# A change to a kernel

A Trainium2 kernel in raw Bass. Each change is traced through the code before it is run; then its result is given, and at the end why.

## The inputs

From the reference program:

~~~python
D_MODEL = 1024
BATCH = 1
SEQ = 512
DEPTH = 2
CHUNK = 64
N_MIXERS = 2
S5_GROUP = 16
S5_GROUPS = D_MODEL // S5_GROUP
S5_STATE = 64
S5_DT_MIN = 0.001
S5_DT_MAX = 0.1
S5_LAMBDA_RE_MAX = -1e-4
DA_HEADS = 8
DA_HEAD_DIM = D_MODEL // DA_HEADS // 2
DA_V_DIM = 2 * DA_HEAD_DIM
ROPE_THETA = 10000.0
Q_BLOCK = 128
MAX_POS_OFFSET = 65536
D_FF = 2816
CONV_WIDTH = 3
EPS = 1e-6
N_S5 = (DEPTH + 1) // 2
N_DA = DEPTH // 2
kernel_name = "hybrid_s5_diffattn_convffn_block"
~~~

The reference program's inputs, by name, type and shape:

~~~text
x: float32 [1, 512, 1024]
c: float32 [1, 1024]
positions: int32 [1, 512]
ada_w: float32 [2, 1024, 6144]
ada_b: float32 [2, 6144]
norm_g: float32 [2, 4, 1024]
s5_a_re: float32 [1, 64, 64]
s5_a_im: float32 [1, 64, 64]
s5_log_dt: float32 [1, 64]
s5_b_re: float32 [1, 64, 64, 16]
s5_b_im: float32 [1, 64, 64, 16]
s5_c_re: float32 [1, 64, 16, 64]
s5_c_im: float32 [1, 64, 16, 64]
s5_d: float32 [1, 1024]
s5_w_glu: float32 [1, 1024, 2048]
da_w_qkv: float32 [1, 1024, 3072]
da_w_o: float32 [1, 1024, 1024]
da_lq1: float32 [1, 64]
da_lk1: float32 [1, 64]
da_lq2: float32 [1, 64]
da_lk2: float32 [1, 64]
da_subln_g: float32 [1, 128]
ffn_w_in: float32 [2, 1024, 5632]
ffn_conv_w: float32 [2, 3, 5632]
ffn_conv_b: float32 [2, 5632]
ffn_w_out: float32 [2, 2816, 1024]
~~~

## The kernel

This version passes the check below. Parts that the changes do not touch are left out, as marked.

~~~python
import math
from contextlib import ExitStack
from functools import partial
import numpy as np
import concourse.bass as bass
from concourse import mybir
F32 = mybir.dt.float32
F32R = mybir.dt.float32r
I32 = mybir.dt.int32
ALU = mybir.AluOpType
ACT = mybir.ActivationFunctionType
AXX = mybir.AxisListType.X
P = 128
D = 1024
SEQ = 512
KT = D // P
UNIT = 2048
DFF = 2816
JT = DFF // P
EPS = 1e-6
CG = 16
GROUPS = D // CG
PAIRS = GROUPS // 2
BL = 8
NB = SEQ // BL
OCTS = 4
PO = PAIRS // OCTS
LAM_MAX = -1e-4
HEADS = 8
HD = 64
QT = SEQ // P
LAMBDA_INIT = 0.8 - 0.6 * math.exp(-0.3)
ROPE_THETA = 10000.0
MASKED = -1e30
N_GLU, N_FIN, N_FOUT, N_V, N_QK, N_WO = KT, JT, 12, 4, HEADS, 4
U_GLU = 0
U_FIN = (N_GLU, N_GLU + N_FIN + N_FOUT + N_V + N_QK + N_WO)
U_FOUT = (U_FIN[0] + N_FIN, U_FIN[1] + N_FIN)
U_V = U_FOUT[0] + N_FOUT
U_QK = U_V + N_V
U_WO = U_QK + N_QK
N_UNITS = U_FOUT[1] + N_FOUT
N_ADA_PE = KT
N_ADA0 = 5
THIRD = UNIT // P
FOUT_K = 4
TWO_PI = 2.0 * math.pi
PI_A = 6.28125
PI_B = float(np.float32(round((TWO_PI - PI_A) * 2.0 ** 19) / 2.0 ** 19))
PI_C = float(np.float32(TWO_PI - PI_A - PI_B))
PI_CLAMP = float(np.nextafter(np.float32(math.pi), np.float32(0)))
ROUND = 1.5 * 2.0 ** 23
HEAD_STEPS = 13
RSQRT_MAGIC = float(0x5F3759DF)
def build(nc, a, out_t):
    ctx = ExitStack()
    with ctx:
        base = [nc.sbuf_base]
        def at(name, shape, dt, offset):
            return nc.alloc_sbuf_tensor_at(name, shape, dt, offset=offset)
        def place(nbytes):
            o = (base[0] + 31) // 32 * 32
            base[0] = o + nbytes
            return o
        def sb(name, shape, dt=F32):
            n = int(np.prod(shape[1:])) * 4
            return at(name, shape, dt, place(n))
        def sem(name):
            return ctx.enter_context(nc.semaphore(name))
        raw_at = place(2 * UNIT * 4)
        raw = at("raw", [P, 2, UNIT], F32, raw_at)
        w_at = place(4 * UNIT * 4)
        whi = at("whi", [P, 2, UNIT], F32R, w_at)
        wlo = at("wlo", [P, 2, UNIT], F32R, w_at + 2 * UNIT * 4)
        x_at = place(KT * SEQ * 4)
        x = at("x", [P, KT, SEQ], F32, x_at)
        h_at = place(2 * KT * SEQ * 4)
        hhi = at("hhi", [P, KT, SEQ], F32R, h_at)
        hlo = at("hlo", [P, KT, SEQ], F32R, h_at + KT * SEQ * 4)
        big_at = place(2 * JT * SEQ * 4)
        wx = at("wx", [P, 2, UNIT], F32R, h_at)
        ghi = at("ghi", [P, JT, SEQ], F32R, big_at)
        glo = at("glo", [P, JT, SEQ], F32R, big_at + JT * SEQ * 4)
        y_late = at("y_late", [P, KT, SEQ], F32, h_at + KT * SEQ * 4)
        y_glu = at("y_glu", [P, KT, SEQ], F32, big_at)
        ada_ring = at("ada_ring", [P, 2, UNIT], F32, big_at + (JT - 8) * SEQ * 4)
        ada_acc = at("ada_acc", [P, 2, UNIT], F32, big_at + (2 * JT - 8) * SEQ * 4)
        ada0_raw = at("ada0_raw", [P, N_ADA0, UNIT], F32, raw_at)
        mod_row = at("mod_row", [1, UNIT], F32, w_at + 3 * UNIT * 4)
        inb_re = at("inb_re", [P, PAIRS, P], F32, w_at)
        inb_im = at("inb_im", [P, PAIRS, P], F32, w_at + PAIRS * P * 4)
        rot_c = at("rot_c", [P, PAIRS, NB], F32, x_at)
        rot_s = at("rot_s", [P, PAIRS, NB], F32, x_at + PAIRS * NB * 4)
        lb_re = at("lb_re", [P, PAIRS, BL, CG], F32, h_at)
        lb_im = at("lb_im", [P, PAIRS, BL, CG], F32, h_at + PAIRS * BL * CG * 4)
        o = big_at
        u = at("u", [P, GROUPS, NB], F32, o); o += GROUPS * NB * 4
        cl_re = at("cl_re", [P, PAIRS, BL + 1, CG], F32, o); o += PAIRS * (BL + 1) * CG * 4
        cl_im = at("cl_im", [P, PAIRS, BL + 1, CG], F32, o); o += PAIRS * (BL + 1) * CG * 4
        toep, kpad, bd = [], None, []
        for i in range(2):
            toep.append(at(f"toep{i}", [P, 2 * PO, BL * CG], F32, o))
            if i == 0:
                bd = [at("bd_re", [P, PAIRS, 2 * CG], F32, o),
                      at("bd_im", [P, PAIRS, 2 * CG], F32, o + PAIRS * 2 * CG * 4)]
            else:
                kpad = at("kpad", [P, KT, (2 * BL - 1) * CG], F32, o)
            o += 2 * PO * BL * CG * 4
        pw_re = at("pw_re", [P, BL + 1, PAIRS], F32, o)
        pw_im = at("pw_im", [P, BL + 1, PAIRS], F32, o + (BL + 1) * PAIRS * 4)
        v_re = at("v_re", [P, PO * NB], F32, o); o += PO * NB * 4
        v_ni = at("v_ni", [P, PO * NB], F32, o); o += PO * NB * 4
        bc_par = at("bc_par", [P, 4, PAIRS, CG], F32, o)
        hx = []
        for i in range(2):
            hx.append(at(f"hx{i}", [P, 2, PO, NB + 1], F32, o)); o += 2 * PO * (NB + 1) * 4
        bb = at("bb", [P, 2, PAIRS, CG], F32, o)
        z = at("z", [P, BL, PO, CG], F32, o); o += BL * PO * CG * 4
        decay = at("decay", [P, PO, NB], F32, o); o += PO * NB * 4
        sel16 = at("sel16", [P, BL, CG], F32, o); o += P * 4
        blk16 = at("blk16", [P, KT, CG], F32, o); o += P * 4
        assert o <= big_at + 2 * JT * SEQ * 4
        o = big_at
        cosb = at("cosb", [P, SEQ], F32, o); o += SEQ * 4
        sinb = at("sinb", [P, SEQ], F32, o); o += SEQ * 4
        v_sb = at("v_sb", [P, QT, D], F32, o); o += QT * D * 4
        ohi = at("ohi", [P, HEADS, SEQ], F32R, o); o += HEADS * SEQ * 4
        olo = at("olo", [P, HEADS, SEQ], F32R, o); o += HEADS * SEQ * 4
        qk = at("qk", [P, 2, 2, SEQ], F32, o); o += 4 * SEQ * 4
        qk_sw = at("qk_sw", [P, 2, SEQ], F32, o); o += 2 * SEQ * 4
        prob = at("prob", [P, 2, 2, SEQ], F32, o); o += 4 * SEQ * 4
        att = at("att", [P, 2, SEQ], F32, o); o += 2 * SEQ * 4
        att_t = at("att_t", [P, 2, SEQ], F32, o); o += 2 * SEQ * 4
        pos_i = at("pos_i", [P, SEQ], I32, o); o += SEQ * 4
        lam_par = at("lam_par", [P, 4 * HD], F32, o); o += 4 * HD * 4
        maskw = at("maskw", [1, 2, P], F32, o); o += 2 * P * 4
        assert o <= big_at + 2 * JT * SEQ * 4
        ca = sb("ca", [P, 2, SEQ])
        cb = sb("cb", [P, 2, SEQ])
        sq = sb("sq", [P, 2, SEQ])
        ssum = sb("ssum", [P, SEQ])
        qk_raw, o_sb = ca, sq[:, 1, :]
        decays = [decay[:], cb[:, 0, :].rearrange("p (g b) -> p g b", b=NB)]
        s5_at = place(2 * SEQ * 4)
        s5s = at("s5s", [P, 32, PAIRS], F32, s5_at)
        diag = at("diag", [P, QT, P], F32, s5_at)
        on = at("on", [P, QT, P], F32, s5_at + SEQ * 4)
        ident = sb("ident", [P, P])
        ones = sb("ones", [P, P])
        modt = sb("modt", [P, 2, 48])
        ada_b = sb("ada_b", [P, 2, 48])
        norm_g = sb("norm_g", [P, 2, 4, KT])
        pre_a = sb("pre_a", [P, 4, KT])
        gate = sb("gate", [P, 4, KT])
        convp = sb("convp", [P, 2, JT, 2, 4])
        cond = sb("cond", [P, 2, KT])
        dskip = sb("dskip", [P, KT])
        col = sb("col", [P, 8])
        nwt = sb("nwt", [P, 4, NB])
        stat = sb("stat", [P, 48])
        gmask = sb("gmask", [P, BL])
        sub_g = sb("sub_g", [P, 1])
        rope_c = sb("rope_c", [P, 2])
        assert base[0] <= nc.sbuf_usable_end, (base[0], nc.sbuf_usable_end)
        psum = ctx.enter_context(nc.psum_tensor("psum", [P, 8, 512], F32))
        krows = nc.dram_tensor("toeplitz_rows", [D, (2 * BL - 1) * CG], F32).ap()
        raw_landed = [sem("raw_landed0"), sem("raw_landed1")]
        split_hi, split_lo, unit_done = sem("split_hi"), sem("split_lo"), sem("unit_done")
        ada0_landed = [sem(f"ada0_landed{i}") for i in range(N_ADA0)]
        ada_landed = [sem("ada_landed0"), sem("ada_landed1")]
        ada_used, ada_added, acc_clear = sem("ada_used"), sem("ada_added"), sem("acc_clear")
        par_in, small_in, u_in, x_in, bc_in = (sem("par_in"), sem("small_in"), sem("u_in"),
                                               sem("x_in"), sem("bc_in"))
        pos_in, lam_in = sem("pos_in"), sem("lam_in")
        out_stored = sem("out_stored")
        dve_step, act_step, pool_step = sem("dve_step"), sem("act_step"), sem("pool_step")
        sel_ready = sem("sel_ready")
        ident_ready, const_ready, cond_ready = (sem("ident_ready"), sem("const_ready"),
                                                sem("cond_ready"))
        tanh_ready, sine_arg, sine_ready = sem("tanh_ready"), sem("sine_arg"), sem("sine_ready")
        tanh_arg = sem("tanh_arg")
        pw_ready, bb_ready, bd_ready = sem("pw_ready"), sem("bb_ready"), sem("bd_ready")
        lb_dve, lb_pool, cl_dve, cl_pool, row0_ready, rot_ready = (
            sem("lb_dve"), sem("lb_pool"), sem("cl_dve"), sem("cl_pool"), sem("row0_ready"),
            sem("rot_ready"))
        row_copied, mod0_psum = sem("row_copied"), sem("mod0_psum")
        u_normed, uab_ready = sem("u_normed"), sem("uab_ready")
        inb_psum, inb_ready = sem("inb_psum"), sem("inb_ready")
        k_psum, k_copied, k_ready, k_stored = (sem("k_psum"), sem("k_copied"), sem("k_ready"),
                                               sem("k_stored"))
        kzero = sem("kzero")
        toep_in = [sem("toep_in0"), sem("toep_in1")]
        usq_ready, usq_added, usum_ready, uvar_psum = (sem("usq_ready"), sem("usq_added"),
                                                       sem("usum_ready"), sem("uvar_psum"))
        mod_psum, mod_ready = sem("mod_psum"), sem("mod_ready")
        umod_rhs, umod_psum, u_ready = sem("umod_rhs"), sem("umod_psum"), sem("u_ready")
        in_psum, in_read, hx_re, hx_im, scanned = (sem("in_psum"), sem("in_read"), sem("hx_re"),
                                                   sem("hx_im"), sem("scanned"))
        y_tile, sqa_ready, yg_ready, sqc_ready = (sem("y_tile"), sem("sqa_ready"), sem("yg_ready"),
                                                  sem("sqc_ready"))
        sum_a, sum_b, sum_c, stat_a, stat_c = (sem("sum_a"), sem("sum_b"), sem("sum_c"),
                                               sem("stat_a"), sem("stat_c"))
        r1_ready, spread1, spread2, row1_psum, row2_psum = (sem("r1_ready"), sem("spread1"), sem("spread2"),
                                                sem("row1_psum"), sem("row2_psum"))
        h_low, half1_hi, half1_lo = sem("h_low"), sem("half1_hi"), sem("half1_lo")
        toep_used, decay_ready = sem("toep_used"), sem("decay_ready")
        y5_psum, z_ready, zt_psum, zt_hi, zt_lo = (sem("y5_psum"), sem("z_ready"),
                                                   sem("zt_psum"), sem("zt_hi"), sem("zt_lo"))
        sig_ready, y_ready = sem("sig_ready"), sem("y_ready")
        sq_ready, sq_added, sq_summed, diag_ready, rs_psum = (
            sem("sq_ready"), sem("sq_added"), sem("sq_summed"), sem("diag_ready"), sem("rs_psum"))
        x_dve, x_pool, gated, t_ready, h_aff, h_hi, h_lo_dve, h_lo_pool = (
            sem("x_dve"), sem("x_pool"), sem("gated"), sem("t_ready"), sem("h_aff"), sem("h_hi"),
            sem("h_lo_dve"), sem("h_lo_pool"))
        tap2, conv_done, gelu_done, g_ready, g_hi, g_lo = (
            sem("tap2"), sem("conv_done"), sem("gelu_done"), sem("g_ready"), sem("g_hi"),
            sem("g_lo"))
        conv_step = sem("conv_step")
        v_copied = sem("v_copied")
        rope_arg, rope_sin, rope_table, lam_exp, lam_arg, lam_ready = (
            sem("rope_arg"), sem("rope_sin"), sem("rope_table"), sem("lam_exp"), sem("lam_arg"),
            sem("lam_ready"))
        raw_copied, swapped, sw_mul, cos_mul, qk_ready = (
            sem("raw_copied"), sem("swapped"), sem("sw_mul"), sem("cos_mul"), sem("qk_ready"))
        half_hi, half_lo, o_copied = sem("half_hi"), sem("half_lo"), sem("o_copied")
        s_psum, nmax_ready, exp_done, att_ready = (sem("s_psum"), sem("nmax_ready"),
                                                   sem("exp_done"), sem("att_ready"))
        mask_ready = sem("mask_ready")
        att_step, smax, hn_step = sem("att_step"), sem("smax"), sem("hn_step")
        rot_init, rot_first, rot_copy = sem("rot_init"), sem("rot_first"), sem("rot_copy")
        attt_psum, attt_copied, o_psum, osq_done = (sem("attt_psum"), sem("attt_copied"),
                                                    sem("o_psum"), sem("osq_done"))
        on_ready, ot_psum, ot_copied, ot_hi, ot_lo = (sem("on_ready"), sem("ot_psum"),
                                                      sem("ot_copied"), sem("ot_hi"),
                                                      sem("ot_lo"))
        def wait(eng, s, n):
            if isinstance(n, int) and n <= 0:
                return
            eng.wait_ge(s, n)
        def pairs(eng, lo, hi, body):
            with eng.Fori(0, (hi - lo) // 2) as i:
                for s in range(2):
                    body(2 * i + (lo + s), s, i + lo // 2)
        def y5_bank(piece):
            return 4 if piece % 2 else 6
        def y_of(r):
            return y_glu if r == 0 else y_late
        def pooled(stat_):
            return 0 if stat_ % 2 else 7 if stat_ == 0 else 4
        def n_added(stat_):
            return sum(pooled(i) for i in range(stat_))
        def n_summed(stat_):
            return KT * stat_ - n_added(stat_)
        POOL_X = ((1, 3, 5), tuple(range(1, KT)), tuple(range(1, KT)), (1, 3, 5))
        def wait_x(eng, r, f):
            before = sum(len(v) for v in POOL_X[:r])
            n = sum(1 for i in POOL_X[r] if i <= f)
            if f in POOL_X[r]:
                eng.wait_ge(x_pool, before + n)
            else:
                eng.wait_ge(x_dve, KT * r - before + f + 1 - n)
        def wait_low(eng, r, f):
            if r:
                eng.wait_ge(h_low, KT * (r - 1) + f + 1)
            else:
                eng.wait_ge(h_lo_pool if f % 2 else h_lo_dve, f // 2 + 1)
        def y_bank(r, f):
            return (0, 1, 2, 3, 4, 5, 0, 1)[f] if r == 2 else (f + 4) % 8
        def wait_y(eng, r, f):
            if r == 2:
                if f % 2:
                    eng.wait_ge(unit_done, U_WO + f // 2 + 1)
                else:
                    eng.wait_ge(y_tile, 6 + f // 2 + 1)
            elif f % 4 == 3:
                eng.wait_ge(unit_done, U_FOUT[r // 2] + 6 * (f // 4) + 6)
            else:
                eng.wait_ge(y_tile, 5 * (r - 1) + 3 * (f // 4) + f % 4 + 1)
        def shift_col(r):
            layer, ffn = (r + 1) // 2, (r + 1) % 2
            return layer, 24 * ffn
        POOL_LB, POOL_CL = (6, 7), (7, 8)
        block = ctx.enter_context(nc.Block())
        @block.sync
        def _(sp):
            sp.dma_start(s5s[:, 0:3, :], a["s5_par"]).then_inc(par_in, 16)
            def load_ada0(n):
                wait(sp, ada_used, n + 1 - N_ADA0)
                sp.dma_start(ada0_raw[:, n % N_ADA0, :], a["ada_w"][n]).then_inc(ada0_landed[n % N_ADA0], 16)
            sp.wait_ge(small_in, 16 * 7)
            load_ada0(0)
            load_ada0(1)
            sp.dma_start(bc_par[:], a["s5_bc"]).then_inc(bc_in, 16)
            sp.dma_start(u[:], a["x_blocks"].rearrange("p (g b) -> p g b", g=GROUPS)).then_inc(u_in, 16)
            for n in range(2, N_ADA_PE):
                load_ada0(n)
            kt = krows.rearrange("(t p) k -> p t k", p=P)
            def store_rows(b):
                sp.wait_ge(k_ready, b + 1)
                sp.dma_start(kt[:, 4 * b:4 * b + 4, :], kpad[:, 4 * b:4 * b + 4, :]).then_inc(k_stored, 16)
                sp.wait_ge(k_stored, 16 * b + 16)
            def load_toeplitz(piece):
                wait(sp, toep_used, piece - 1)
                for s in range(BL):
                    src = krows[2 * PO * CG * piece:2 * PO * CG * (piece + 1), CG * s:CG * s + BL * CG]
                    sp.dma_start(toep[piece % 2][CG * s:CG * (s + 1), :, :],
                                 src.rearrange("(g c) k -> c g k", c=CG)).then_inc(toep_in[piece % 2], 16)
            store_rows(0)
            sp.wait_ge(k_psum, 2)
            load_toeplitz(0)
            store_rows(1)
            load_toeplitz(1)
            sp.wait_ge(ada_used, N_ADA_PE)
            for n in range(2):
                sp.dma_start(raw[:, n, :], a["units"][n]).then_inc(raw_landed[n], 16)
            for piece in range(2, OCTS):
                load_toeplitz(piece)
            sp.wait_ge(hx_re, OCTS)
            sp.wait_ge(hx_im, OCTS)
            sp.dma_start(x[:], a["x_t"].rearrange("(t p) s -> p t s", p=P)).then_inc(x_in, 16)
            def load_unit(n, s, half):
                sp.wait_ge(split_lo, n - 1)
                sp.dma_start(raw[:, s, :], a["units"][n]).then_inc(raw_landed[s], 16)
            def load_ada(m, s):
                wait(sp, ada_added, m - 1)
                sp.dma_start(ada_ring[:, s, :], a["ada_w"][m + N_ADA_PE]).then_inc(ada_landed[s], 16)
            sp.wait_ge(y5_psum, OCTS)
            load_ada(0, 0)
            load_ada(1, 1)
            load_unit(2, 0, None)
            load_unit(3, 1, None)
            def load_both(i, s, half):
                load_ada(2 * i + 4, 0)
                load_unit(i + 4, s, half)
                load_ada(2 * i + 5, 1)
            load_ada(2, 0)
            load_ada(3, 1)
            pairs(sp, 0, N_GLU + 10, load_both)
            pairs(sp, N_GLU + 14, U_V + 2, load_unit)
            sp.wait_ge(unit_done, U_V)
            sp.dma_start(pos_i[:], a["positions"].partition_broadcast(P)).then_inc(pos_in, 16)
            sp.dma_start(lam_par[:], a["lam_par"].partition_broadcast(P)).then_inc(lam_in, 16)
            pairs(sp, U_V + 2, U_QK + 4, load_unit)
            def swap(h, s, half):
                sp.wait_ge(raw_copied, 2 * h + 2)
                if not isinstance(h, int) or h >= 1:
                    sp.wait_ge(qk_ready, 2 * h)
                for q in range(4):
                    sp.dma_start(qk_sw[32 * (q ^ 1):32 * (q ^ 1) + 32, :, :],
                                 qk_raw[32 * q:32 * q + 32, :, :]).then_inc(swapped, 16)
                load_unit(h + (U_QK + 4), s, None)
            swap(0, 0, None)
            swap(1, 1, None)
            pairs(sp, 2, HEADS, swap)
            pairs(sp, U_WO + 4, N_UNITS, load_unit)
            for f in range(KT):
                wait_x(sp, 3, f)
                sp.dma_start(out_t[P * f:P * (f + 1), :], x[:, f, :]).then_inc(out_stored, 16)
            sp.wait_ge(out_stored, 16 * KT)
        @block.gpsimd
        def _(pool):
            steps = [0]
            def link(ins):
                steps[0] += 1
                ins.then_inc(pool_step, 1)
                pool.wait_ge(pool_step, steps[0])
            link(nc.gpsimd.memset(ident[:], 0.0))
            nc.gpsimd.affine_select(out=ident[:], in_=ident[:], compare_op=ALU.not_equal, fill=1.0,
                                    base=0, pattern=[[-1, P]], channel_multiplier=1).then_inc(ident_ready, 1)
            nc.gpsimd.memset(ones[:], 1.0).then_inc(const_ready, 1)
            nc.gpsimd.memset(col[:, 0:1], 1.0 / D).then_inc(const_ready, 1)
            nc.gpsimd.memset(rot_c[:, :, 0], 1.0).then_inc(rot_init, 1)
            nc.gpsimd.memset(rot_s[:, :, 0], 0.0).then_inc(rot_init, 1)
            for q in range(8):
                pool.wait_ge(usq_ready, q + 1)
                if q == 0:
                    nc.gpsimd.tensor_copy(ssum[:], sq[:, 0, :]).then_inc(usq_added, 1)
                else:
                    pool.wait_ge(usq_added, q)
                    nc.gpsimd.tensor_tensor(ssum[:], ssum[:], sq[:, q % 2, :], ALU.add).then_inc(usq_added, 1)
            pool.wait_ge(pw_ready, 1)
            pool.wait_ge(bb_ready, 1)
            ta = cb[:, 0, :].rearrange("p (g c) -> p g c", c=CG)
            tb = cb[:, 1, :].rearrange("p (g c) -> p g c", c=CG)
            def over_c(v):
                return v.unsqueeze(2).broadcast_to([P, PAIRS, CG])
            n_rows = {}
            def complex_rows(dr, di, pr, pi, vr, vi, done):
                nc.gpsimd.tensor_tensor(dr, pr, vr, ALU.mult).then_inc(pool_step, 1)
                nc.gpsimd.tensor_tensor(ta, pi, vi, ALU.mult).then_inc(pool_step, 1)
                nc.gpsimd.tensor_tensor(di, pr, vi, ALU.mult).then_inc(pool_step, 1)
                steps[0] += 3
                link(nc.gpsimd.tensor_tensor(tb, pi, vr, ALU.mult))
                nc.gpsimd.tensor_tensor(dr, dr, ta, ALU.subtract).then_inc(done, 1)
                nc.gpsimd.tensor_tensor(di, di, tb, ALU.add).then_inc(done, 1)
                n_rows[done] = n_rows.get(done, 0) + 2
                pool.wait_ge(done, n_rows[done])
            for s in POOL_LB:
                pr, pi = over_c(pw_re[:, s, :]), over_c(pw_im[:, s, :])
                complex_rows(lb_re[:, :, s, :], lb_im[:, :, s, :], pr, pi, bb[:, 0], bb[:, 1], lb_pool)
            pool.wait_ge(rot_first, 1)
            pool.wait_ge(rot_init, 2)
            m = 1
            while m < NB:
                n = min(m, NB - 1 - m)
                t = cb[:, :, :].rearrange("p a s -> p (a s)")[:, 0:PAIRS * n].rearrange("p (g b) -> p g b", b=n)
                em_c = rot_c[:, :, m:m + 1].broadcast_to([P, PAIRS, n])
                em_s = rot_s[:, :, m:m + 1].broadcast_to([P, PAIRS, n])
                oc, os = rot_c[:, :, m + 1:m + 1 + n], rot_s[:, :, m + 1:m + 1 + n]
                ic, is_ = rot_c[:, :, 1:1 + n], rot_s[:, :, 1:1 + n]
                if n > 0:
                    link(nc.gpsimd.tensor_tensor(oc, ic, em_c, ALU.mult))
                    link(nc.gpsimd.tensor_tensor(t, is_, em_s, ALU.mult))
                    link(nc.gpsimd.tensor_tensor(oc, oc, t, ALU.subtract))
                    link(nc.gpsimd.tensor_tensor(os, ic, em_s, ALU.mult))
                    link(nc.gpsimd.tensor_tensor(t, is_, em_c, ALU.mult))
                    link(nc.gpsimd.tensor_tensor(os, os, t, ALU.add))
                m *= 2
            nc.gpsimd.memset(col[:, 7:8], 0.0).then_inc(rot_ready, 1)
            for k in POOL_CL:
                complex_rows(cl_re[:, :, k, :], cl_im[:, :, k, :], over_c(pw_re[:, k, :]),
                             over_c(pw_im[:, k, :]), bc_par[:, 2], bc_par[:, 3], cl_pool)
            pool.wait_ge(small_in, 16 * 7)
            pool.wait_ge(sel_ready, 1)
            tk = cb[:, 0, 0:KT * CG].rearrange("p (t c) -> p t c", c=CG)
            link(nc.gpsimd.tensor_tensor(tk, sel16[:, 0:1, :].broadcast_to([P, KT, CG]),
                                         dskip[:].unsqueeze(2).broadcast_to([P, KT, CG]), ALU.mult))
            for b in range(2):
                pool.wait_ge(k_copied, b + 1)
                k0 = kpad[:, 4 * b:4 * b + 4, (BL - 1) * CG:BL * CG]
                nc.gpsimd.tensor_tensor(k0, k0, tk[:, 4 * b:4 * b + 4, :], ALU.add).then_inc(k_ready, 1)
            pool.wait_ge(k_ready, 2)
            for piece in range(OCTS):
                wait(pool, scanned, piece - 1)
                dst, g = decays[piece % 2], slice(PO * piece, PO * piece + PO)
                link(nc.gpsimd.tensor_copy(dst, s5s[:, 18, g].unsqueeze(2).broadcast_to([P, PO, NB])))
                nc.gpsimd.memset(dst[:, :, 0], 0.0).then_inc(decay_ready, 1)
            def add_squares(stat_):
                for f in range(pooled(stat_)):
                    q = KT * stat_ + f
                    pool.wait_ge(sq_ready, q + 1)
                    if f == 0:
                        wait(pool, sq_summed, n_summed(stat_))
                        nc.gpsimd.tensor_copy(ssum[:], sq[:, q % 2, :]).then_inc(sq_added, 1)
                    else:
                        pool.wait_ge(sq_added, n_added(stat_) + f)
                        nc.gpsimd.tensor_tensor(ssum[:], ssum[:], sq[:, q % 2, :], ALU.add).then_inc(sq_added, 1)
            def residual(r):
                for f in POOL_X[r]:
                    pool.wait_ge(gated, KT * r + f + 1)
                    nc.gpsimd.tensor_tensor(x[:, f, :], x[:, f, :], y_of(r)[:, f, :], ALU.add).then_inc(x_pool, 1)
            def odd_low():
                for f in range(1, KT, 2):
                    pool.wait_ge(h_hi, f + 1)
                    nc.gpsimd.tensor_tensor(hlo[:, f, :], cb[:, f // 2 % 2, :], hhi[:, f, :].bitcast(F32),
                                            ALU.subtract).then_inc(h_lo_pool, 1)
            def ffn_low(layer, lo=0, hi=JT):
                def body(j, s, half):
                    pool.wait_ge(gelu_done, j + (layer * JT + 1))
                    pool.wait_ge(conv_done, 2 * j + (2 * layer * JT + 2))
                    nc.gpsimd.tensor_tensor(ca[:, s, :], ca[:, s, :], cb[:, s, :], ALU.mult).then_inc(g_ready, 1)
                    pool.wait_ge(g_hi, j + (layer * JT + 1))
                    nc.gpsimd.tensor_tensor(glo[:, j, :], ca[:, s, :], ghi[:, j, :].bitcast(F32),
                                            ALU.subtract).then_inc(g_lo, 1)
                pairs(pool, lo, hi, body)
            pool.wait_ge(zt_psum, OCTS)
            for i in range(2):
                nc.gpsimd.memset(ada_acc[:, i, :], 0.0).then_inc(acc_clear, 1)
            add_squares(0)
            pool.wait_ge(mod_psum, 2)
            for i in range(2):
                nc.gpsimd.memset(ada_acc[:, i, :], 0.0).then_inc(acc_clear, 1)
            residual(0)
            odd_low()
            ffn_low(0, 0, 6)
            pool.wait_ge(mod_psum, 3)
            nc.gpsimd.memset(ada_acc[:, 0, :], 0.0).then_inc(acc_clear, 1)
            ffn_low(0, 6, JT)
            residual(1)
            nc.gpsimd.memset(maskw[0:1, 0, 0:HD], MASKED).then_inc(mask_ready, 1)
            nc.gpsimd.memset(maskw[0:1, 0, HD:P], 0.0).then_inc(mask_ready, 1)
            nc.gpsimd.memset(maskw[0:1, 1, :], 1.0).then_inc(mask_ready, 1)
            def rope(h, s):
                for i in range(2):
                    pool.wait_ge(raw_copied, 2 * h + (i + 1))
                    if not isinstance(h, int) or h >= 2:
                        pool.wait_ge(s_psum, 4 * h - 4)
                    nc.gpsimd.tensor_tensor(qk[:, s, i, :], qk_raw[:, i, :], cosb[:], ALU.mult).then_inc(cos_mul, 1)
                pool.wait_ge(swapped, 64 * h + 64)
                for i in range(2):
                    nc.gpsimd.tensor_tensor(qk_sw[:, i, :], qk_sw[:, i, :], sinb[:], ALU.mult).then_inc(sw_mul, 1)
                for i in range(2):
                    pool.wait_ge(sw_mul, 2 * h + (i + 1))
                    pool.wait_ge(cos_mul, 2 * h + (i + 1))
                    nc.gpsimd.tensor_tensor(qk[:, s, i, :], qk[:, s, i, :], qk_sw[:, i, :], ALU.add).then_inc(qk_ready, 1)
            def o_low(h, s):
                pool.wait_ge(ot_hi, h + 1)
                nc.gpsimd.tensor_tensor(olo[:, h, :], cb[:, s, :], ohi[:, h, :].bitcast(F32),
                                        ALU.subtract).then_inc(ot_lo, 1)
            pool.sem_inc(ot_lo, 2)
            pool.wait_ge(rope_table, 1)
            for h in range(3):
                rope(h, h % 2)
            def head(h, s, half):
                o_low(h - 4, s)
                rope(h - 1, 1 - s)
            pairs(pool, 4, HEADS, head)
            o_low(HEADS - 4, 0)
            rope(HEADS - 1, 1)
            for h in range(HEADS - 3, HEADS):
                o_low(h, h % 2)
            residual(2)
            ffn_low(1)
            residual(3)
        @block.scalar
        def _(act):
            A = nc.scalar.activation
            for i, (dst, name) in enumerate(((cond[:, 0, :], "c_cols"), (ada_b[:], "ada_b"),
                                             (norm_g[:], "norm_g"), (dskip[:], "d_cols"),
                                             (convp[:], "conv_par"), (sub_g[:], "sub_g"),
                                             (rope_c[:], "rope_c"))):
                act.dma_start(dst, a[name]).then_inc(small_in, 16)
            act.wait_ge(par_in, 16)
            A(s5s[:, 3, :], s5s[:, 2, :], ACT.Tanh, scale=1.0 / 16).then_inc(tanh_ready, 1)
            act.wait_ge(small_in, 16 * 7)
            A(cond[:, 1, :], cond[:, 0, :], ACT.Silu).then_inc(cond_ready, 1)
            act.wait_ge(tanh_arg, 1)
            A(s5s[:, 8, :], s5s[:, 6, :], ACT.Tanh, scale=0.5).then_inc(tanh_ready, 1)
            act.wait_ge(sine_arg, 1)
            A(s5s[:, 13:17, :], s5s[:, 9:13, :], ACT.Sin).then_inc(sine_ready, 1)
            act.wait_ge(u_in, 16)
            uf = u[:, :, :].rearrange("p g b -> p (g b)")
            for q in range(8):
                wait(act, usq_added, q - 1)
                A(sq[:, q % 2, :], uf[:, SEQ * q:SEQ * (q + 1)], ACT.Square).then_inc(usq_ready, 1)
            act.wait_ge(bc_in, 16)
            for i, cl in enumerate((cl_re, cl_im)):
                A(cl[:, :, 0, :], bc_par[:, 2 + i], ACT.Copy).then_inc(row0_ready, 1)
            act.wait_ge(bb_ready, 1)
            for i, lb in enumerate((lb_re, lb_im)):
                A(lb[:, :, 0, :], bb[:, i], ACT.Copy).then_inc(row0_ready, 1)
            act.wait_ge(ada_used, N_ADA_PE)
            A(mod_row[:].rearrange("p (b k) -> p b k", b=4), psum[0:1, 0:4, :], ACT.Copy).then_inc(row_copied, 1)
            for t in range(16):
                act.wait_ge(inb_psum, t + 1)
                if t == 8:
                    act.wait_ge(mod0_psum, 1)
                dst = (inb_re if t < 8 else inb_im)[:, 4 * (t % 8):4 * (t % 8) + 4, :]
                A(dst, psum[:, 2 + t % 2, :].rearrange("p (g k) -> p g k", g=4), ACT.Copy).then_inc(inb_ready, 1)
            act.wait_ge(umod_psum, 1)
            uab = s5s[:, 22:26, :].rearrange("p a g -> p (a g)")
            A(uab, psum[:, 6, NB:NB + 2 * GROUPS], ACT.Copy).then_inc(uab_ready, 1)
            act.wait_ge(uab_ready, 1)
            for piece in range(OCTS):
                act.wait_ge(u_normed, piece + 1)
                for g in range(2 * PO * piece, 2 * PO * (piece + 1)):
                    ins = A(u[:, g, :], u[:, g, :], ACT.Identity, scale=uab[:, g:g + 1],
                            bias=uab[:, GROUPS + g:GROUPS + g + 1])
                ins.then_inc(u_ready, 1)
                if piece == 1:
                    act.wait_ge(kzero, 1)
                    for b in range(2):
                        act.wait_ge(k_psum, b + 1)
                        A(kpad[:, 4 * b:4 * b + 4, (BL - 1) * CG:],
                          psum[:, 4 + b, :].rearrange("p (t k) -> p t k", t=4), ACT.Copy).then_inc(k_copied, 1)
            def split_high(n, s, half):
                act.wait_ge(raw_landed[s], 16 * half + 16)
                if not isinstance(n, int) or n >= 2:
                    act.wait_ge(unit_done, n - 1)
                A(whi[:, s, :], raw[:, s, :], ACT.Copy).then_inc(split_hi, 1)
            def z_steps(piece):
                act.wait_ge(y5_psum, piece + 1)
                wait(act, zt_psum, piece)
                for b in range(2):
                    A(z[:, :, 4 * b:4 * b + 4, :].rearrange("p t g c -> p g t c"),
                      psum[:, y5_bank(piece) + b, :].rearrange("p (g t c) -> p g t c", g=4, t=BL),
                      ACT.Gelu_apprx_tanh).then_inc(z_ready, 1)
            def zt_steps(piece):
                for b in range(2):
                    act.wait_ge(zt_psum, piece + 1)
                    for g2 in range(2):
                        dst = hhi[:, 2 * piece + g2, :].rearrange("p (b t) -> p t b", t=BL)
                        src = psum[:, 2 + b, :].rearrange("p (t g b) -> p g t b", t=4, g=2)
                        ins = A(dst[:, 4 * b:4 * b + 4, :], src[:, g2], ACT.Copy)
                    ins.then_inc(zt_hi, 1)
            for piece in range(OCTS):
                z_steps(piece)
                zt_steps(piece)
                if piece < 2:
                    act.wait_ge(in_psum, 2 * piece + 2)
                    split_high(piece, piece, 0)
            def square(stat_, f, src):
                q = KT * stat_ + f
                if q >= 2:
                    st, g = divmod(q - 2, KT)
                    if g < pooled(st):
                        act.wait_ge(sq_added, n_added(st) + g + 1)
                    else:
                        act.wait_ge(sq_summed, n_summed(st) + g + 1 - pooled(st))
                A(sq[:, q % 2, :], src, ACT.Square).then_inc(sq_ready, 1)
            def glu(i, s, half, last=False):
                act.wait_ge(unit_done, i + 1)
                if not isinstance(i, int) or i >= 2:
                    act.wait_ge(y_ready, i - 1)
                A(ca[:, s, :], psum[:, 2 * s + 1, :], ACT.Sigmoid).then_inc(sig_ready, 1)
                if not last:
                    split_high(i + 2, s, half + 1)
                act.wait_ge(y_ready, i + 1)
                if not isinstance(i, int) or i >= 2:
                    act.wait_ge(sq_added, i - 1)
                A(sq[:, s, :], y_glu[:, i, :], ACT.Square).then_inc(sq_ready, 1)
                if last:
                    split_high(i + 2, s, half + 1)
            glu(0, 0, 0)
            glu(1, 1, 0)
            pairs(act, 2, N_GLU - 2, glu)
            glu(N_GLU - 2, 0, N_GLU // 2 - 1)
            glu(N_GLU - 1, 1, N_GLU // 2 - 1, last=True)
            def next_input():
                for f in range(KT):
                    wait_x(act, 0, f)
                    square(1, f, x[:, f, :])
                layer, c0 = shift_col(0)
                for f in range(KT):
                    shift = modt[:, layer, c0 + f:c0 + f + 1]
                    act.wait_ge(t_ready, f + 1)
                    if f % 2:
                        if f >= 5:
                            act.wait_ge(h_lo_pool, f // 2 - 1)
                        A(cb[:, f // 2 % 2, :], ca[:, f % 2, :], ACT.Identity, bias=shift)
                    A(hhi[:, f, :], ca[:, f % 2, :], ACT.Identity, bias=shift).then_inc(h_hi, 1)
            def tile_squares(r, f):
                y, g = psum[:, y_bank(r, f), :], gate[:, r, f:f + 1]
                wait_y(act, r, f)
                wait(act, sum_a, 7 * (r - 1) + f - 2 if f > 2 else 0)
                A(sq[:, f % 2, :] if f else ssum[:], y, ACT.Square).then_inc(sqa_ready, 1)
                A(y_late[:, f, :], y, ACT.Copy, scale=g).then_inc(yg_ready, 1)
                if r < 3:
                    wait(act, sum_c, 7 * (r - 1) + f - 2 if f > 2 else 0)
                    A(ca[:, f % 2, :] if f else cb[:, 1, :], y, ACT.Square, scale=g).then_inc(sqc_ready, 1)
            def spread_first(r):
                act.wait_ge(r1_ready, r)
                for t in range(QT):
                    ins = A(diag[:, t, :], ident[:], ACT.Copy, scale=stat[:, 16 + t:17 + t])
                ins.then_inc(spread1, 1)
            def high(r):
                layer, c0 = shift_col(r)
                for f in range(KT):
                    act.wait_ge(t_ready, KT * r + f + 1)
                    A(hhi[:, f, :], psum[:, 4 + 2 * (f % 2), :], ACT.Identity,
                      bias=modt[:, layer, c0 + f:c0 + f + 1]).then_inc(h_hi, 1)
            def ffn(layer):
                n0, g0 = U_FIN[layer], layer * JT
                def body(j, s, half):
                    act.wait_ge(unit_done, j + (n0 + 1))
                    if not isinstance(j, int) or j >= 2:
                        act.wait_ge(g_lo, j + (g0 - 1))
                    for i, dst in enumerate((ca, cb)):
                        A(dst[:, s, :], psum[:, 2 * s + i, :], ACT.Identity,
                          scale=convp[:, layer, j, i, 2:3], bias=convp[:, layer, j, i, 3:4]).then_inc(tap2, 1)
                    split_high(j + (n0 + 2), s, half + n0 // 2 + 1)
                    act.wait_ge(conv_done, 2 * j + (2 * g0 + 1))
                    A(ca[:, s, :], ca[:, s, :], ACT.Gelu_apprx_tanh).then_inc(gelu_done, 1)
                    act.wait_ge(g_ready, j + (g0 + 1))
                    A(ghi[:, j, :], ca[:, s, :], ACT.Copy).then_inc(g_hi, 1)
                body(0, 0, 0)
                body(1, 1, 0)
                pairs(act, 2, JT, body)
                r, m0 = 2 * layer + 1, U_FOUT[layer]
                pairs(act, m0 + 2, m0 + 8, split_high)
# ... lines 671 to 692 left out
            def copy_projections(h, s):
                act.wait_ge(unit_done, h + (U_QK + 1))
                if not isinstance(h, int) or h >= 1:
                    act.wait_ge(cos_mul, 2 * h)
                    act.wait_ge(swapped, 64 * h)
                for i in range(2):
                    A(qk_raw[:, i, :], psum[:, 2 * s + i, :], ACT.Copy,
                      scale=HD ** -0.5 if i == 0 else 1.0).then_inc(raw_copied, 1)
            def half_high(h, s, half, part):
                n = h + (U_QK + 1)
                act.wait_ge(raw_landed[1 - s], 16 * (half + (U_QK // 2 + 1) + s))
                act.wait_ge(unit_done, n - 1)
                c = slice(part * UNIT // 2, (part + 1) * UNIT // 2)
                ins = A(whi[:, 1 - s, c], raw[:, 1 - s, c], ACT.Copy)
                ins.then_inc(split_hi if part else half_hi, 1)
            def out_copy(h, s):
                act.wait_ge(ot_psum, h + 1)
                act.wait_ge(ot_lo, h + 1)
                A(cb[:, s, :], psum[:, 6, :], ACT.Copy, scale=sub_g[:, 0:1]).then_inc(ot_copied, 1)
            def out_high(h, s):
                act.wait_ge(ot_copied, h + 1)
                A(ohi[:, h, :], cb[:, s, :], ACT.Copy).then_inc(ot_hi, 1)
# ... lines 715 to 724 left out
            def turned(h, qt):
                pb, width = qt % 2, (qt + 1) * P
                act.wait_ge(attt_psum, 4 * h + (qt + 1))
                if not isinstance(h, int) or 4 * h + qt >= 2:
                    act.wait_ge(o_psum, 4 * h + (qt - 1))
                A(att_t[:, pb, 0:width], psum[:, 6, 0:width], ACT.Copy).then_inc(attt_copied, 1)
            def copy_output(h):
                act.wait_ge(o_psum, 4 * h + 4)
                if not isinstance(h, int) or h >= 1:
                    act.wait_ge(on_ready, h)
                A(sq[:, 0, :], psum[:, 7, :], ACT.Square).then_inc(osq_done, 1)
                A(o_sb, psum[:, 7, :], ACT.Copy).then_inc(o_copied, 1)
# ... lines 737 to 771 left out
            def spare_high(part):
                act.wait_ge(raw_landed[0], 16 * (U_WO // 2 + 2))
                act.wait_ge(unit_done, U_WO)
                c = slice(part * UNIT // 2, (part + 1) * UNIT // 2)
                ins = A(wx[:, 0, c], raw[:, 0, c], ACT.Copy)
                ins.then_inc(split_hi if part else half_hi, 1)
# ... lines 778 to 802 left out
        def _(dve):
            steps = [0]
            TT, TS, STT = nc.vector.tensor_tensor, nc.vector.tensor_scalar, nc.vector.scalar_tensor_tensor
            def count(ins):
                steps[0] += 1
                return ins.then_inc(dve_step, 1)
            def here():
                dve.wait_ge(dve_step, steps[0])
            def link(ins):
                count(ins)
                here()
            def signal(s):
                here()
                dve.sem_inc(s, 1)
# ... lines 817 to 826 left out
            def reduced(dst_sin, dst_cos, ang, t, lk):
                lk(TS(t, ang, 1.0 / TWO_PI, ROUND, ALU.mult, ALU.add))
                lk(TS(t, t, -ROUND, None, ALU.add))
                lk(STT(dst_sin, t, -PI_A, ang, ALU.mult, ALU.add))
                lk(STT(dst_sin, t, -PI_B, dst_sin, ALU.mult, ALU.add))
                lk(STT(dst_sin, t, -PI_C, dst_sin, ALU.mult, ALU.add))
                lk(TS(dst_sin, dst_sin, PI_CLAMP, -PI_CLAMP, ALU.min, ALU.max))
                lk(STT(dst_cos, dst_sin, -1.0, dst_sin, ALU.mult, ALU.max))
                lk(TS(dst_cos, dst_cos, -1.0, math.pi / 2, ALU.mult, ALU.add))
# ... lines 836 to 844 left out
            S = [s5s[:, i, :] for i in range(32)]
# ... lines 846 to 848 left out
            def exp_from_tanh(dst, t):
                link(TS(t0, t, -1.0, 1.0, ALU.mult, ALU.add))
                link(nc.vector.reciprocal(t1, t0))
                link(TS(t0, t, 1.0, None, ALU.add))
                link(TT(dst, t0, t1, ALU.mult))
# ... lines 854 to 880 left out
                def over(v):
                    return v.broadcast_to([P, m, PAIRS])
# ... lines 883 to 907 left out
            def over_c(v):
                return v.unsqueeze(2).broadcast_to([P, PAIRS, CG])
            ta = ca[:, 0, :].rearrange("p (g c) -> p g c", c=CG)
            tb = ca[:, 1, :].rearrange("p (g c) -> p g c", c=CG)
            def complex_rows(dr, di, pr, pi, vr, vi, done=None):
                count(TT(dr, pr, vr, ALU.mult))
                count(TT(ta, pi, vi, ALU.mult))
                count(TT(di, pr, vi, ALU.mult))
                link(TT(tb, pi, vr, ALU.mult))
                count(TT(dr, dr, ta, ALU.subtract))
                link(TT(di, di, tb, ALU.add))
# ... lines 919 to 952 left out
            G = 2 * PO
# ... lines 954 to 957 left out
            def output_powers(ks):
                for k in ks:
                    if k not in POOL_CL:
                        complex_rows(cl_re[:, :, k, :], cl_im[:, :, k, :], over_c(pw_re[:, k, :]),
                                     over_c(pw_im[:, k, :]), bc_par[:, 2], bc_par[:, 3])
# ... lines 963 to 978 left out
            W = PO * NB
            def flat(v):
                return v.rearrange("p g b -> p (g b)")
            def split_low(n, s, half):
                dve.wait_ge(split_hi, n + 1)
                TT(wlo[:, s, :], raw[:, s, :], whi[:, s, :].bitcast(F32), ALU.subtract).then_inc(split_lo, 1)
# ... lines 985 to 1037 left out
            def ada_step(m, e, k, slot):
                dve.wait_ge(ada_landed[e], 16 * k[1])
                wait(dve, ada_added, m)
                STT(ada_acc[:, slot, :], ada_ring[:, e, :], cond[:, 1, bass.ds(k[0], 1)],
                    ada_acc[:, slot, :], ALU.mult, ALU.add).then_inc(ada_added, 1)
            def glu_ada(m, k, e):
                ada_step(m, e, (k, k + 1), e)
# ... lines 1045 to 1059 left out
            def spread_rsqrt(stat_):
                dve.wait_ge(sq_summed, n_summed(stat_ + 1))
                rsqrt(stat[:, 16:16 + QT], psum[:, 4, 0:QT], 1.0, link)
                TT(diag[:], ident[:].unsqueeze(1).broadcast_to([P, QT, P]),
                   stat[:, 16:16 + QT].unsqueeze(2).broadcast_to([P, QT, P]), ALU.mult).then_inc(diag_ready, 1)
                dve.wait_ge(rs_psum, stat_ + 1)
            def gate_tile(r, f, rs):
                return STT(y_glu[:, f, :], y_glu[:, f, :], gate[:, r, f:f + 1], rs, ALU.mult, ALU.mult)
            def add_tile(r, f):
                if f not in POOL_X[r]:
                    y = y_of(r)
                    dve.wait_ge(gated, KT * r + f + 1)
                    TT(x[:, f, :], x[:, f, :], y[:, f, :], ALU.add).then_inc(x_dve, 1)
# ... lines 1073 to 1085 left out
                def low(f):
                    dve.wait_ge(h_hi, f + 1)
                    STT(hlo[:, f, :], ca[:, f % 2, :], modt[:, layer, c0 + f:c0 + f + 1],
                        hhi[:, f, :].bitcast(F32), ALU.add, ALU.subtract).then_inc(h_lo_dve, 1)
# ... lines 1090 to 1135 left out
            def gate_late(r, f):
                TT(y_late[:, f, :], y_late[:, f, :], psum[:, 5, :], ALU.mult).then_inc(gated, 1)
                add_tile(r, f)
            def next_input(r, extra):
                layer, c0 = shift_col(r)
                def low(f):
                    dve.wait_ge(h_hi, KT * r + f + 1)
                    STT(hlo[:, f, :], psum[:, 4 + 2 * (f % 2), :], modt[:, layer, c0 + f:c0 + f + 1],
                        hhi[:, f, :].bitcast(F32), ALU.add, ALU.subtract).then_inc(h_low, 1)
                both_roots(r)
                dve.wait_ge(row1_psum, r)
# ... lines 1147 to 1149 left out
                for f in range(KT):
                    wait_x(dve, r, f)
                    if f >= 2:
                        dve.wait_ge(h_low, KT * (r - 1) + f - 1)
                    STT(psum[:, 4 + 2 * (f % 2), :], x[:, f, :], pre_a[:, r + 1, f:f + 1], psum[:, 7, :],
                        ALU.mult, ALU.mult).then_inc(t_ready, 1)
# ... lines 1156 to 1173 left out
                    def ada(e):
                        if third is not None:
                            k = 2 * j + (e - 8 * third)
                            ada_step(2 * j + (2 * N_GLU + e), e, (k, j + (N_GLU + 1)), third % 2)
# ... lines 1178 to 1204 left out
            def value_copies(half):
                dve.wait_ge(unit_done, U_V + 2 * half + 2)
                for t in range(QT):
                    nc.vector.tensor_copy(v_sb[:, t, 512 * half:512 * half + 512],
                                          psum[:, 4 * half + t, :]).then_inc(v_copied, 1)
# ... lines 1210 to 1231 left out
            def row_max(h, qt):
                pb, width = qt % 2, (qt + 1) * P
                dve.wait_ge(s_psum, 4 * h + (qt + 1))
                nc.vector.tensor_reduce(stat[:, 8 * pb + 2:8 * pb + 4], psum[:, 4:6, 0:width], AXX, ALU.max,
                                        negate=True).then_inc(nmax_ready, 1)
# ... lines 1237 to 1251 left out
                def lk(ins):
                    k[0] += 1
                    ins.then_inc(hn_step, 1)
                    dve.wait_ge(hn_step, HEAD_STEPS * h + k[0])
# ... lines 1256 to 1330 left out
            def second_low(half):
                c = slice(half * UNIT // 2, (half + 1) * UNIT // 2)
                dve.wait_ge(split_hi if half else half1_hi, U_FIN[1] + 2 if half else 1)
                TT(wlo[:, 1, c], raw[:, 1, c], whi[:, 1, c].bitcast(F32),
                   ALU.subtract).then_inc(split_lo if half else half1_lo, 1)
# ... lines 1336 to 1348 left out
        def _(pe):
            M = nc.tensor.matmul
            def ada_unit(k, s):
                pe.wait_ge(ada0_landed[s], 16 * (k // N_ADA0) + 16)
                for b in range(4):
                    ins = M(psum[0:1, b, :], cond[:, 1, k:k + 1], ada0_raw[:, s, 512 * b:512 * b + 512],
                            start=(k == 0), stop=(k == KT - 1))
                ins.then_inc(ada_used, 1)
            def reduce_acc(slot, col0):
                for f in range(THIRD):
                    ins = M(psum[:, 7, col0 + f:col0 + f + 1], ada_acc[:, slot, P * f:P * f + P],
                            ones[:, 0:1], start=True, stop=True)
                ins.then_inc(mod_psum, 1)
# ... lines 1362 to 1398 left out
            def out_of(piece, j, g2):
                return psum[64 * g2:64 * g2 + 64, y5_bank(piece) + j // 4,
                            P * (j % 4):P * (j % 4) + P]
# ... lines 1402 to 1422 left out
            def back(piece):
                pe.wait_ge(z_ready, 2 * piece + 2)
                wait(pe, zt_lo, 2 * piece)
                for t in range(BL):
                    ins = nc.tensor.transpose(psum[:, 2 + t // 4, P * (t % 4):P * (t % 4) + P],
                                              z[:, t].rearrange("p g c -> p (g c)"), ident[:])
                ins.then_inc(zt_psum, 1)
# ... lines 1430 to 1473 left out
            def glu(i, s, half):
                if not isinstance(i, int) or i >= 2:
                    pe.wait_ge(y_ready, i - 1)
                gemm(i, s, hhi, hlo)
            def first_unit(ks):
                for k in ks:
                    pe.wait_ge(zt_lo, 2 * (k // 2 + 1))
                    for half in range(2):
                        ins = gemm_step(0, KT * half + k, hhi, hlo)
                return ins
# ... lines 1484 to 1531 left out
                def body(j, s, half):
                    if not isinstance(j, int) or j >= 2:
                        pe.wait_ge(conv_done, 2 * j + (2 * g0 - 2))
                    first = isinstance(j, int) and j == 0
                    gemm(j + n0, s, hhi, hlo, (lambda k: wait_low(pe, 0, k)) if first else None)
# ... lines 1537 to 1565 left out
                        def step(k, f):
                            row = FOUT_K * v + (k - 2)
                            w = slice(512 * k + P * f, 512 * k + P * f + P)
                            out = psum[:, b0 + f, :]
                            M(out, whi[:, s, w], ghi[:, row, :], start=(fixed and row == 0), stop=False)
                            M(out, whi[:, s, w], glo[:, row, :], start=False, stop=False)
                            return M(out, wlo[:, s, w], ghi[:, row, :], start=False,
                                     stop=(fixed and row == JT - 1))
# ... lines 1574 to 1647 left out
            def turn_out(h):
                pe.wait_ge(on_ready, h + 1)
                pe.wait_ge(attt_copied, min(4 * h + 7, 4 * HEADS) if isinstance(h, int) else 4 * h + 7)
                for t in range(QT):
                    ins = nc.tensor.transpose(psum[:, 6, P * t:P * t + P], on[:, t, :], ident[:])
                ins.then_inc(ot_psum, 1)
# ... lines 1654 to 1663 left out
            def wo_step(m, k):
                pe.wait_ge(ot_lo, k + 3)
                for half in range(2):
                    ins = gemm_step(m % 2, KT * half + k, ohi, olo)
                return ins
# ... lines 1669 to 1680 left out
            def head(h, s, half, first=False):
                attend(h - 2, s, project(h, s), first)
            def early_output(steps_):
                for m, k in steps_:
                    if k == 0:
                        pe.wait_ge(split_lo, U_WO + m + 1)
                        pe.wait_ge(raw_copied, 2 * (HEADS - 1 + m))
                    wo_step(m, k)
                    yield
# ... lines 1690 to 1720 left out
def _pair_units(w, rows, left, right, n):
    w = w.reshape(KT, P, -1) if rows is None else rows(w)
    out = np.empty((n, P, 2, KT, P), np.float32)
    for i in range(n):
        for q, c in enumerate((left(i), right(i))):
            out[i, :, q] = w[:, :, c:c + P].transpose(1, 0, 2)
    return out.reshape(n, P, UNIT)
def _units(inp):
    def glu_rows(w):
        return w.reshape(OCTS, PO, 2, CG, -1).transpose(0, 2, 1, 3, 4).reshape(KT, P, -1)
    def down_units(w):
        w = w.reshape(JT, P, D)
        padded = np.concatenate([np.zeros((2, P, D), np.float32), w])
        return padded.reshape(6, FOUT_K, P, 2, 512).transpose(3, 0, 2, 1, 4).reshape(N_FOUT, P, UNIT)
# ... lines 1735 to 1744 left out
def _ada_units(w):
    rows = w.reshape(2, KT, P, 3, UNIT)
    first = rows[0, :, :, 0]
    rest = rows[0, :, :, 1:].transpose(0, 2, 1, 3)
    second = rows[1].transpose(2, 0, 1, 3)
    return np.concatenate([v.reshape(-1, P, UNIT) for v in (first, rest, second)])
def _cols(v):
    return v.reshape(-1, P).T
def _layout(inp):
    def state(v):
        v = v.reshape(PAIRS, 2, 64, *v.shape[2:])
        return v.transpose(1, 2, 0, *range(3, v.ndim)).reshape(P, PAIRS, *v.shape[3:])
# ... lines 1757 to 1762 left out
    return {
# ... lines 1764 to 1775 left out
        "rope_c": np.stack([np.tile(inv, P // half), sign], axis=1),
# ... lines 1777 to 1781 left out
def kernel(**inputs):
# ... lines 1783 to 1788 left out
    aps = {k: nc.dram_tensor(f"in_{k}", v.shape, _mybir.dt.from_np(v.dtype), kind="ExternalInput").ap()
           for k, v in arrays.items()}
    out = nc.dram_tensor("out_t", (D, SEQ), F32, kind="ExternalOutput").ap()
# ... lines 1792 to 1795 left out
~~~

## The check

Each version is built for the chip and then run in the instruction-level simulator with its race detector on. The run must end, and the outputs must be finite and agree with the reference within bounds. A version can fail by a data race, a semaphore race, a deadlock, NaN or inf, wrong values, a read of memory that it has not written, or a refusal by the build. The simulator fills memory that was never written with NaN and refuses most reads of bytes that still belong to an earlier tile.

## Change 1, to the kernel above

~~~diff
--- before.py
+++ after.py
@@ -251,7 +251,7 @@
             return sum(pooled(i) for i in range(stat_))
         def n_summed(stat_):
             return KT * stat_ - n_added(stat_)
-        POOL_X = ((1, 3, 5), tuple(range(1, KT)), tuple(range(1, KT)), (1, 3, 5))
+        POOL_X = ((1, 3, 5), (), (), ())
         def wait_x(eng, r, f):
             before = sum(len(v) for v in POOL_X[:r])
             n = sum(1 for i in POOL_X[r] if i <= f)
@@ -477,6 +477,7 @@
             nc.gpsimd.memset(ada_acc[:, 0, :], 0.0).then_inc(acc_clear, 1)
             ffn_low(0, 6, JT)
             residual(1)
+            pool.wait_ge(h_low, KT)
             nc.gpsimd.memset(maskw[0:1, 0, 0:HD], MASKED).then_inc(mask_ready, 1)
             nc.gpsimd.memset(maskw[0:1, 0, HD:P], 0.0).then_inc(mask_ready, 1)
             nc.gpsimd.memset(maskw[0:1, 1, :], 1.0).then_inc(mask_ready, 1)
~~~

### Trace

1. Hunk 1 changes `POOL_X` from `((1,3,5), 1..7, 1..7, (1,3,5))` to `((1,3,5), (), (), ())`. It touches `x`, `y_late` and semaphores `x_pool`, `x_dve`, `gated`, through `wait_x`, `residual` and `add_tile`. Hunk 2 adds `pool.wait_ge(h_low, KT)` on GpSimd, between `residual(1)` and the three `maskw` memsets.

2. Who performs the adds now? `add_tile` runs `TT(x[:, f, :], x[:, f, :], y[:, f, :], ALU.add).then_inc(x_dve, 1)` when `f not in POOL_X[r]`. For r=1 that becomes f=0..7, and `residual(1)` is empty. `gate_late(r, f)` always ends in `add_tile(r, f)`, and it is the printed place that increments `gated` for late tiles. The old Pool adds waited up to `gated` = KT*r+8 in rounds 1 and 2, and up to KT*r+6 in round 3. The loop calling `gate_late` is left out (in next_input), but the old round-1 wait for 16 requires all eight increments. Every tile has exactly one adder.

3. Counts. Round 0 puts 5 increments on `x_dve` (f=0,2,4,6,7) and 3 on `x_pool`. In `wait_x` at r=1, before=3 and n=0, giving 8-3+f+1: 6 at f=0, 10 at f=4, 13 at f=7. DVE supplies 5+8=13. At r=2 the values run 14 to 21. At r=3 they run 22 to 29, against 5+24=29 increments. The output loop `wait_x(sp, 3, f)` is therefore met by the exact tile. `x_pool` stays at 3 and is not waited on after round 0 by `wait_x`. The numbers agree.

4. Read after write on DVE: the gate product writes `y_late[:, f, :]` and increments `gated`; `add_tile` waits `gated >= KT*r+f+1`, 16 for the last tile of r=1. The normalising `STT` reads `x[:, f, :]` after `wait_x(dve, r, f)`. Both same-engine dependencies have completion semaphores, as the Trainium skill demands, since the pipeline drain does not make data visible. The add's operands are SBUF fp32 at full 128 partitions, which is legal.

5. Could a later write destroy `y_late` before the add? `y_late` starts at `h_at + KT*SEQ*4`, the bytes of `hlo`. `low(f)` writes `hlo[:, f, :]` after `h_hi`, which follows `t_ready` for that tile, which follows `wait_x`. The add of tile f has then finished. Earlier it was the Pool read that needed this ordering; the same chain carries it on `x_dve`.

6. What did `residual(1)` protect on Pool? Its last wait was `gated >= 16`, before the `maskw` memsets. `maskw` lies in the `big` area: cosb 2, sinb 2, v_sb 16, ohi 16, olo 16, qk 8, qk_sw 4, prob 8, att 4, att_t 4, pos_i 2, lam_par 1 KiB put it at 83 KiB. That lies inside `glo` (44 to 88 KiB) and inside slot 1 of `ada_acc` (80 to 88 KiB). Readers include the layer-0 down matmuls and `reduce_acc`. Does the new wait cover them? `h_low` reaches 8 only after `low(7)` of r=1. That follows `h_hi`, `t_ready` 16 and `wait_x(dve, 1, 7)`, whose add itself waited `gated` 16. The new point is later than the old one, so whatever `gated` 16 ordered is still ordered. Later rope writes to `qk` stand behind it too.

7. Does the new wait close a cycle? `h_low` is incremented by DVE in `next_input(1, ...)`, fed by ACT `high(1)` and PE row matmuls. Before the wait Pool has finished `ffn_low(0, 6, JT)`, the last Pool product the down projection needs. After it come mask, rope and `o_low`, all attention-side. The body using `extra` is left out; printed lines show no round-1 input waiting on `mask_ready`, `cos_mul` or `qk_ready`. `h_low` has one incrementing line, only rises, and 8 is the end of round 1, so no foreign increment meets it.

8. `residual(2)` removed its `gated` waits before `ffn_low(1)`. There j=0 waits `gelu_done >= 23` and `conv_done >= 46`. `gelu_done` follows ACT's `unit_done` for `U_FIN[1]`, hence PE's use of layer-1 `hhi`/`hlo`, hence all round-2 tiles. The writes to `ca` and `glo` (over `olo`, `prob`, `att`) come after the output projection, whose steps waited `ot_lo`. Middle and last j use the same waits, plus `g_hi`.

9. `residual(3)` empty leaves Pool with nothing after `ffn_low(1)`; the final stores depend on `x_dve` alone. Did DVE rely on `x_pool` to know Pool had finished with `cb` or `qk_raw`? Round-2 `tile_squares` begins behind `wait_y`, which needs projection matmuls behind `ot_lo` up to head 7, and Pool issues rope(7) before its last `o_low` calls; those adds also feed the scores. The reuse remains ordered.

10. No certain fault is found. The riskiest access is the `maskw` memset over `glo` and `ada_acc`, closed by `pool.wait_ge(h_low, KT)`. Residual risk is in unseen `extra` work and the final combine. The forecast is that the version passes.

Verdict before the run: it passes the check (chance of passing: 88 in 100).

### Result

The version passed the check. It also gave the right result on a Trainium2 chip.

## Why change 1 passed

A near version failed with a data race:

~~~text
RaceCondition: Single-core race (core 0)
READ(glo_57) without proper synchronization with prior op WRITE(maskw_102) which is Pool instruction #155, but this READ is only synchronized with Pool instructions through #153.
Prior Instruction I-746 :  PL Memset out=[dt.float32@maskw_102_set:[[256, 1], [1, 64]]] mode=Const constant=4048155338  update:S[mask_ready]++1
Current Instruction I-6708 :  PE Matmult out=[dt.float32@psum_set+2048:[[4096, 128], [1, 512]]] in=[dt.float32r@glo_57_set+9728:[[11264, 128], [1, 512]], dt.float32r@whi_50_set+2560:[[4096, 128], [1, 128]]] start_tensor_calc=False stop_tensor_calc=False tile_size=(128, 128) tile_position=(0, 0) 
~~~

From that version to this one:

~~~diff
--- before.py
+++ after.py
@@ -478,4 +478,5 @@
             ffn_low(0, 6, JT)
             residual(1)
+            pool.wait_ge(h_low, KT)
             nc.gpsimd.memset(maskw[0:1, 0, 0:HD], MASKED).then_inc(mask_ready, 1)
             nc.gpsimd.memset(maskw[0:1, 0, HD:P], 0.0).then_inc(mask_ready, 1)
~~~

The weak spot is the first `maskw` memset after `residual(1)`. `maskw` starts 83 KiB into the `big` area, and `glo` fills 44 to 88 KiB of it. The layer-0 down matmuls still read `glo` there. In the earlier kernel, `residual(1)` waited on `gated` up to 16 before the memsets. With `POOL_X[1]` empty it issues no wait at all.

The added `pool.wait_ge(h_low, KT)` supplies the order. `h_low` reaches 8 only after `low(7)` of round 1. That follows `h_hi`, `t_ready` and `wait_x(dve, 1, 7)`, whose add waited for `gated` 16. Tile 7 itself passed `wait_y`, which needs all 12 down units in `unit_done`.

The near version lacks only this line. Its message names memset I-746 on `maskw_102` and matmul I-6708 reading `glo_57_set+9728`. That is 38912 bytes into `glo`, so the row read covers 82 to 84 KiB and takes in the start of `maskw`. The deciding rule is the message's: nothing synchronised the read with Pool past #153, and the memset is #155. The overlap itself comes from the code's offsets. The chip run of the present version also gave the right result; the near version on a chip is not run.

The trace in hindsight. Step 6 decided it: it placed `maskw` at 83 KiB inside `glo`, named the layer-0 down matmuls as readers, and followed `h_low` 8 back to `gated` 16. The near message confirms that overlap. Recounting gives `x_dve` 5+24=29, `wait_x` 6 to 13, 14 to 21 and 22 to 29, and 23 and 46 in step 8. Step 2 inferred the left-out loop calling `gate_late` from the old count of 16, and step 7 rested on the left-out body using `extra`; the pass settles that neither hides a deadlock in the simulator run.

To carry over. When work moves off an engine and its loop becomes empty, list the waits that loop held and check that the engine's next writes into aliased memory are still ordered after the old readers.
